# Smaller split-weight and heap pools, with a reordered Strassen weight preparation step

A Trainium2 kernel in Tile, reviewed for correctness before it was run.

## The reference

~~~python
import jax, jax.numpy as jnp
from jax import lax
import numpy as np
D_MODEL = 1024
BATCH = 1
SEQ = 512
DEPTH = 1
GRID_W = 64
CTX_LEN = 256
EPS = 1e-6
N_MOD = 6
SGU_WIDTH = 1024
SGU_CHUNK = 128
SGU_GROUPS = 8
SGU_GROUP_DIM = SGU_WIDTH // SGU_GROUPS
GLA_HEADS = 4
GLA_KEY_DIM = D_MODEL // 2
GLA_VAL_DIM = D_MODEL
GLA_HEAD_K = GLA_KEY_DIM // GLA_HEADS
GLA_HEAD_V = GLA_VAL_DIM // GLA_HEADS
GLA_RANK = 16
GLA_GATE_NORMALIZER = 16.0
GLA_CHUNK = 64
D_FF = 2816
CONV_K = 3
IN_SPLITS = (SGU_WIDTH, SGU_WIDTH, GLA_KEY_DIM, GLA_VAL_DIM, D_MODEL, D_MODEL, GLA_KEY_DIM, GLA_VAL_DIM, 2 * GLA_RANK)
D_IN = sum(IN_SPLITS)
OFF_KVG = sum(IN_SPLITS[:6])
kernel_name = "hybrid_sgu_gla_convglu_prefix_dit"
def _split(z, sizes):
    offs = [int(o) for o in np.cumsum(sizes)[:-1]]
    return jnp.split(z, offs, axis=-1)
def _rms_norm(x, g):
    xf = x.astype(jnp.float32)
    y = xf * lax.rsqrt(jnp.mean(xf * xf, axis=-1, keepdims=True) + EPS)
    return (y * g.astype(jnp.float32)).astype(x.dtype)
def _layer_norm(x, g, b):
    xf = x.astype(jnp.float32)
    mu = jnp.mean(xf, axis=-1, keepdims=True)
    var = jnp.mean(jnp.square(xf - mu), axis=-1, keepdims=True)
    y = (xf - mu) * lax.rsqrt(var + EPS)
    return (y * g.astype(jnp.float32) + b.astype(jnp.float32)).astype(x.dtype)
def _modulate(h, shift, scale):
    return h * (1 + scale) + shift
def _spatial_gating(u, vs, ln_g, ln_b, w_s, b_s):
    bsz, length, _ = u.shape
    n = length // SGU_CHUNK
    vn = _layer_norm(vs, ln_g, ln_b).reshape(bsz, n, SGU_CHUNK, SGU_GROUPS, SGU_GROUP_DIM)
    s = jnp.einsum('gpq,bnqgc->bnpgc', w_s, vn) + b_s.T[:, :, None]
    return u * s.reshape(bsz, length, SGU_WIDTH)
def _heads(a, hd):
    return a.reshape(a.shape[0], a.shape[1], GLA_HEADS, hd).astype(jnp.float32)
def _log_decay(lr, w2, b2):
    z = (lr @ w2 + b2).astype(jnp.float32)
    la = jax.nn.log_sigmoid(z) / GLA_GATE_NORMALIZER
    return la.reshape(lr.shape[0], lr.shape[1], GLA_HEADS, GLA_HEAD_K)
def _gla_direction(q, k, v, log_a, s0):
    bsz, t, h, _ = k.shape
    n = t // GLA_CHUNK
    def chunks(a):
        return a.reshape(bsz, n, GLA_CHUNK, h, a.shape[-1])
    k, v, log_a = chunks(k), chunks(v), chunks(log_a)
    b = jnp.cumsum(log_a, axis=2)
    b_last = b[:, :, -1:]
    k_dec = k * jnp.exp(b_last - b)
    cm = lambda a: jnp.moveaxis(a, 1, 0)
    xs_state = (cm(k_dec), cm(v), cm(jnp.exp(b_last[:, :, 0])))
    if q is None:
        def step_state(s, xs):
            kd, vv, dec = xs
            return dec[..., None] * s + jnp.einsum('bchk,bchv->bhkv', kd, vv), None
        s_final, _ = lax.scan(step_state, s0, xs_state)
        return None, s_final
    q = chunks(q)
    q_dec = q * jnp.exp(b)
    k_inv = k * jnp.exp(-b)
    mask = jnp.tril(jnp.ones((GLA_CHUNK, GLA_CHUNK), dtype=bool))
    scores = jnp.where(mask, jnp.einsum('bnchk,bnshk->bnhcs', q_dec, k_inv), 0.0)
    o_intra = jnp.einsum('bnhcs,bnshv->bnchv', scores, v)
    def step(s, xs):
        qd, kd, vv, dec = xs
        o = jnp.einsum('bchk,bhkv->bchv', qd, s)
        return dec[..., None] * s + jnp.einsum('bchk,bchv->bhkv', kd, vv), o
    s_final, o_inter = lax.scan(step, s0, (cm(q_dec),) + xs_state)
    o = o_intra + jnp.moveaxis(o_inter, 0, 1)
    return o.reshape(bsz, t, h, -1), s_final
def _gla_bidir(q, k, v, lr, w2, b2, s0f, s0b):
    la_f = _log_decay(lr[..., :GLA_RANK], w2[0], b2[0])
    la_b = _log_decay(lr[..., GLA_RANK:], w2[1], b2[1])
    flip = lambda a: None if a is None else a[:, ::-1]
    o_f, s_f = _gla_direction(q, k, v, la_f, s0f)
    o_b, s_b = _gla_direction(flip(q), flip(k), flip(v), flip(la_b), s0b)
    o = None if q is None else o_f + flip(o_b)
    return o, s_f, s_b
def _token_mixer(h, w_in, sgu_ln_g, sgu_ln_b, sgu_w, sgu_b, gla_w2, gla_b2, gla_norm_g,
                 w_br_a, w_br_b, w_o, s0f, s0b):
    z = h @ w_in
    u, vs, q, r, ga, gb, k, v, lr = _split(z, IN_SPLITS)
    a = _spatial_gating(jax.nn.gelu(u, approximate=False), jax.nn.gelu(vs, approximate=False),
                        sgu_ln_g, sgu_ln_b, sgu_w, sgu_b)
    qh = _heads(q, GLA_HEAD_K) * (GLA_HEAD_K ** -0.5)
    o, s_f, s_b = _gla_bidir(qh, _heads(k, GLA_HEAD_K), _heads(v, GLA_HEAD_V), lr, gla_w2, gla_b2, s0f, s0b)
    o = o * lax.rsqrt(jnp.mean(o * o, axis=-1, keepdims=True) + EPS)
    o = o.reshape(h.shape[0], h.shape[1], GLA_VAL_DIM) * gla_norm_g.astype(jnp.float32)
    ob = o.astype(h.dtype) * jax.nn.silu(r)
    merged = jax.nn.sigmoid(ga) * (a @ w_br_a) + jax.nn.sigmoid(gb) * (ob @ w_br_b)
    return merged @ w_o, s_f, s_b
def _context_states(hc, w_in, gla_w2, gla_b2, s0):
    k, v, lr = _split(hc @ w_in[:, OFF_KVG:], IN_SPLITS[6:])
    _, s_f, s_b = _gla_bidir(None, _heads(k, GLA_HEAD_K), _heads(v, GLA_HEAD_V), lr, gla_w2, gla_b2, s0, s0)
    return s_f, s_b
def _conv_ffn(h, rows, w_up, conv_w, conv_b, w_down):
    bsz, length, _ = h.shape
    a, val = _split(h @ w_up, (D_FF, D_FF))
    img = a.reshape(bsz, rows, length // rows, D_FF)
    a = lax.conv_general_dilated(img, conv_w[:, :, None, :], (1, 1), 'SAME',
                                 dimension_numbers=('NHWC', 'HWIO', 'NHWC'),
                                 feature_group_count=D_FF) + conv_b
    return (jax.nn.gelu(a.reshape(bsz, length, D_FF), approximate=False) * val) @ w_down
def setup_inputs(seed: int = 0) -> dict:
    key = jax.random.key(seed)
    ks = jax.random.split(key, 32)
    def nrm(k, shape, scale):
        return jax.random.normal(k, shape, jnp.float32) * scale
    def gain(k, shape):
        return 1.0 + nrm(k, shape, 0.1)
    D = D_MODEL
    return {
        "x": nrm(ks[0], (BATCH, SEQ, D), 1.0),
        "c": nrm(ks[1], (BATCH, D), 1.0),
        "ctx": nrm(ks[2], (BATCH, CTX_LEN, D), 1.0),
        "c_ctx": nrm(ks[3], (D,), 1.0),
        "w_ada": nrm(ks[4], (DEPTH, D, N_MOD * D), 0.5 * D ** -0.5),
        "b_ada": nrm(ks[5], (DEPTH, N_MOD * D), 0.01),
        "norm1_g": gain(ks[6], (DEPTH, D)),
        "norm2_g": gain(ks[7], (DEPTH, D)),
        "w_in": nrm(ks[8], (DEPTH, D, D_IN), D ** -0.5),
        "sgu_ln_g": gain(ks[9], (DEPTH, SGU_WIDTH)),
        "sgu_ln_b": nrm(ks[10], (DEPTH, SGU_WIDTH), 0.01),
        "sgu_w": nrm(ks[11], (DEPTH, SGU_GROUPS, SGU_CHUNK, SGU_CHUNK), 0.5 * SGU_CHUNK ** -0.5),
        "sgu_b": gain(ks[12], (DEPTH, SGU_GROUPS, SGU_CHUNK)),
        "gla_w2": nrm(ks[13], (DEPTH, 2, GLA_RANK, GLA_KEY_DIM), GLA_RANK ** -0.5),
        "gla_b2": nrm(ks[14], (DEPTH, 2, GLA_KEY_DIM), 0.1),
        "gla_norm_g": gain(ks[15], (DEPTH, GLA_VAL_DIM)),
        "w_br_a": nrm(ks[16], (DEPTH, SGU_WIDTH, D), SGU_WIDTH ** -0.5),
        "w_br_b": nrm(ks[17], (DEPTH, GLA_VAL_DIM, D), GLA_VAL_DIM ** -0.5),
        "w_o": nrm(ks[18], (DEPTH, D, D), D ** -0.5),
        "ffn_w_up": nrm(ks[19], (DEPTH, D, 2 * D_FF), D ** -0.5),
        "ffn_conv_w": nrm(ks[20], (DEPTH, CONV_K, CONV_K, D_FF), 1.0 / CONV_K),
        "ffn_conv_b": nrm(ks[21], (DEPTH, D_FF), 0.01),
        "ffn_w_down": nrm(ks[22], (DEPTH, D_FF, D), D_FF ** -0.5),
        "final_norm_g": gain(ks[23], (D,)),
    }
def reference(x, c, ctx, c_ctx, w_ada, b_ada, norm1_g, norm2_g, w_in, sgu_ln_g, sgu_ln_b, sgu_w, sgu_b,
              gla_w2, gla_b2, gla_norm_g, w_br_a, w_br_b, w_o, ffn_w_up, ffn_conv_w, ffn_conv_b,
              ffn_w_down, final_norm_g):
    bsz, seq, _ = x.shape
    rows = seq // GRID_W
    s0 = jnp.zeros((bsz, GLA_HEADS, GLA_HEAD_K, GLA_HEAD_V), jnp.float32)
    for l in range(DEPTH):
        last = l == DEPTH - 1
        sh1x, sc1x, g1x, sh2x, sc2x, g2x = jnp.split((jax.nn.silu(c) @ w_ada[l] + b_ada[l])[:, None, :], N_MOD, axis=-1)
        sh1c, sc1c, g1c, sh2c, sc2c, g2c = jnp.split(jax.nn.silu(c_ctx) @ w_ada[l] + b_ada[l], N_MOD, axis=-1)
        tm = (w_in[l], sgu_ln_g[l], sgu_ln_b[l], sgu_w[l], sgu_b[l], gla_w2[l], gla_b2[l], gla_norm_g[l],
              w_br_a[l], w_br_b[l], w_o[l])
        hc = _modulate(_rms_norm(ctx, norm1_g[l]), sh1c, sc1c)
        if last:
            s_f, s_b = _context_states(hc, w_in[l], gla_w2[l], gla_b2[l], s0)
        else:
            y_c, s_f, s_b = _token_mixer(hc, *tm, s0, s0)
        hx = _modulate(_rms_norm(x, norm1_g[l]), sh1x, sc1x)
        y_x, _, _ = _token_mixer(hx, *tm, s_f, s_b)
        x = x + g1x * y_x
        hx2 = _modulate(_rms_norm(x, norm2_g[l]), sh2x, sc2x)
        x = x + g2x * _conv_ffn(hx2, rows, ffn_w_up[l], ffn_conv_w[l], ffn_conv_b[l], ffn_w_down[l])
        if not last:
            ctx = ctx + g1c * y_c
            hc2 = _modulate(_rms_norm(ctx, norm2_g[l]), sh2c, sc2c)
            ctx = ctx + g2c * _conv_ffn(hc2, 1, ffn_w_up[l], ffn_conv_w[l], ffn_conv_b[l], ffn_w_down[l])
    return _rms_norm(x, final_norm_g)
_drawn_inputs = setup_inputs
def setup_inputs(seed=0):
    import zlib
    import numpy as np
    out = dict(_drawn_inputs(seed))
    spreads = {}
    factors = {'ctx': 4.032,
     'c_ctx': 6.136,
     'b_ada': 5.034,
     'sgu_ln_g': 8.0,
     'sgu_ln_b': 64.0,
     'sgu_b': 4.652,
     'gla_w2': 2.708,
     'gla_b2': 8.0,
     'gla_norm_g': 5.028,
     'ffn_conv_b': 31.983}
    for name, (base, spread) in spreads.items():
        noise = np.random.default_rng([zlib.crc32(name.encode()), seed]).standard_normal(out[name].shape)
        drawn = base * np.exp(spread * noise) if base else spread * noise
        out[name] = __import__('jax').numpy.asarray(drawn.astype(out[name].dtype))
    for name, factor in factors.items():
        out[name] = (out[name] * factor).astype(out[name].dtype)
    return out
~~~

## The kernel before

This version passed the check below.

Parts that the change does not touch are left out, as marked.

~~~python
from contextlib import ExitStack
import concourse.bass as bass
import concourse.tile as tile
from concourse import mybir
from concourse.masks import make_identity
from concourse._compat import with_exitstack
F32 = mybir.dt.float32
F32R = mybir.dt.float32r
BF16 = mybir.dt.bfloat16
U32 = mybir.dt.uint32
AF = mybir.ActivationFunctionType
ALU = mybir.AluOpType
AX = mybir.AxisListType
P = 128
D = 1024
S = 512
LC = 256
KT = 8
NH = 4
FF = 2816
FT = 22
GW = 64
EPS = 1e-6
O_U, O_VS, O_Q, O_R, O_GA, O_GB, O_K, O_V, O_LR = 0, 1024, 2048, 2560, 3584, 4608, 5632, 6144, 7168
HEAP = 44
LATE = 27
AHEAD = 3
@with_exitstack
def backbone_kernel(
    stack: ExitStack,
    tc: tile.TileContext,
    x, c, ctx, c_ctx, w_ada, b_ada, norm1_g, norm2_g, w_in, sgu_ln_g, sgu_ln_b, sgu_w, sgu_b,
    gla_w2, gla_b2, gla_norm_g, w_br_a, w_br_b, w_o, ffn_w_up, ffn_conv_w, ffn_conv_b,
    ffn_w_down, final_norm_g, out,
):
    nc = tc.nc
    V, A, G, T = nc.vector, nc.scalar, nc.gpsimd, nc.tensor
    cp = stack.enter_context(tc.tile_pool(name="cp", bufs=1))
    wp = stack.enter_context(tc.tile_pool(name="wp", bufs=5))
    hp = stack.enter_context(tc.tile_pool(name="hp", bufs=HEAP))
    lp = stack.enter_context(tc.tile_pool(name="lp", bufs=LATE))
    sp = stack.enter_context(tc.tile_pool(name="sp", bufs=8))
    pm = stack.enter_context(tc.tile_pool(name="pm", bufs=4, space=bass.MemoryType.PSUM))
    pg = stack.enter_context(tc.tile_pool(name="pg", bufs=4, space=bass.MemoryType.PSUM))
    cnt = [0]
    def nm(s):
        cnt[0] += 1
        return f"{s}_{cnt[0]}"
    def heap(shape, dt=F32, s="h"):
        return hp.tile(shape, dt, tag="h", name=nm(s))
    def late(shape, dt=F32, s="l"):
        return lp.tile(shape, dt, tag="l", name=nm(s))
    def small(n, s="s"):
        return sp.tile([P, n], F32, tag=f"sm{n}", name=nm(s))
    def mm():
        return pm.tile([P, 512], F32, tag="mm", name=nm("mm"))
    def gl():
        return pg.tile([P, 512], F32, tag="gl", name=nm("gl"))
    def const(shape, s, dt=F32):
        return cp.tile(shape, dt, tag=s, name=s)
    dma = nc.sync.dma_start
    def traced():
        return nc.cur_bb.bb.instructions
    def in_order(start, *engines):
        last = {}
        for i in traced()[start:]:
            e = i.engine
            if e in engines:
                if e in last:
                    tc.add_manual_dep(i, last[e], mybir.DependencyInfo(
                        mybir.DependencyClass.NoSync, mybir.DependencyReason.DATA), reason="in_order")
                last[e] = i.name
    def behind(start, name):
        for i in traced()[start:]:
            tc.add_manual_dep(i, name, mybir.DependencyInfo(
                mybir.DependencyClass.NoSync, mybir.DependencyReason.DATA), reason="behind")
    def table_for(func):
        name = [i.name for i in traced() if i.engine == nc.scalar.engine][-1]
        start = len(traced())
        A.preload_act_table(func)
        behind(start, name)
    ident = const([P, P], "ident")
    make_identity(nc, ident)
    ones = const([P, P], "ones")
    G.memset(ones, 1.0)
    maskf = const([P, P], "maskf")
    G.affine_select(out=maskf, in_=ones, pattern=[[1, P]], base=0, channel_multiplier=-1,
                    compare_op=ALU.is_ge, fill=0.0)
    maskb = const([P, P], "maskb")
    G.affine_select(out=maskb, in_=ones, pattern=[[-1, P]], base=0, channel_multiplier=1,
                    compare_op=ALU.is_ge, fill=0.0)
    eps_t = const([P, 1], "eps_t")
    G.memset(eps_t, EPS)
    one_t = const([P, 1], "one_t")
    G.memset(one_t, 1.0)
    masks = (maskf.bitcast(U32), maskb.bitcast(U32))
    r8 = lambda ap: ap.rearrange("(a p) -> a p", p=P)
    adma = nc.scalar.dma_start
    A.preload_act_table_set("natural_log_exp_and_others")
    rows_a = late([72, P], s="rows")
    for o, ap in ((0, c[0]), (8, c_ctx), (16, norm1_g[0]), (24, b_ada[0])):
        adma(rows_a[o:o + ap.shape[0] // P, :], r8(ap))
    def tok_load(ap, n, pool):
        tiles = []
        for t in range(n):
            pair = [pool([P, 512], s="xin") for _ in range(2)]
            for hf in range(2):
                dma(pair[hf], ap[t * P:(t + 1) * P, hf * 512:(hf + 1) * 512])
            tiles.append(pair)
        return tiles
    START = len(traced())
    xin = tok_load(x[0], 4, heap)
    specs, loads, last_load = [], [], {}
    def raw_tile(kn, n):
        return wp.tile([P, kn, n], F32, tag="raw", name=nm("raw"), bufs=4)
    def split_new(raw, kn, n):
        wh = wp.tile([P, kn, n], F32R, tag="wh", name=nm("wh"))
        wl = wp.tile([P, kn, n], F32R, tag="wl", name=nm("wl"))
        A.copy(wh, raw)
        V.tensor_tensor(wl, raw, wh.bitcast(F32), op=ALU.subtract)
        return wh, wl
    def w_cols(w, c0, n=P, k0=0, kn=KT, scaled=False):
        ap = w[k0 * P:(k0 + kn) * P, c0:c0 + n].rearrange("(k p) c -> p k c", p=P)
        held = []
        def load():
            held.append(raw_tile(kn, n))
            dma(held[0], ap)
            last_load["cols"] = traced()[-1].name
        def split():
            if not scaled:
                return split_new(held.pop(), kn, n)
            raw = held.pop()
            wh = wp.tile([P, kn, n], F32R, tag="wh", name=nm("wh"))
            wl = wp.tile([P, kn, n], F32R, tag="wl", name=nm("wl"))
            for kk in range(kn):
                g_ = gng[:, k0 + kk:k0 + kk + 1]
                A.mul(wh[:, kk, :], raw[:, kk, :], g_)
                V.scalar_tensor_tensor(wl[:, kk, :], raw[:, kk, :], g_, wh[:, kk, :].bitcast(F32), op0=ALU.mult,
                                       op1=ALU.subtract)
            return wh, wl
        loads.append((len(specs), load))
        specs.append(split)
    def w_wide(w, scaled=False):
        for hf in range(2):
            for k in range(KT // 2):
                w_cols(w, hf * 512, 512, 2 * k, 2, scaled)
    def w_strassen(w, c0, add_b12=False, low_first=False):
        base = len(specs)
        blk = lambda kh, nh, j: w[(4 * kh + 2 * j) * P:(4 * kh + 2 * j + 2) * P, c0 + nh * 512:c0 + nh * 512 + 512]
        raws = {}
        tt = [None, None]
        def load_raw(name, kh, nh, j):
            def load():
                raws[name, j] = raw_tile(2, 512)
                dma(raws[name, j], blk(kh, nh, j).rearrange("(k p) c -> p k c", p=P))
                last_load[name] = traced()[-1].name
            return load
        def add_rows(j, kh, nh):
            for kk in range(2):
                G.dma_start(tt[j][kk], blk(kh, nh, j)[kk * P:(kk + 1) * P, :], accum_op=ALU.add)
        def load_b12(j):
            def load():
                load_raw("b12", 0, 1, j)()
                if add_b12:
                    G.dma_start(raws["b12", j], blk(0, 0, j).rearrange("(k p) c -> p k c", p=P), accum_op=ALU.add)
            return load
        def load_t(j):
            def load():
                tt[j] = [(late if low_first else heap)([P, 512], s="tt") for _ in range(2)]
                start = len(traced())
                for kk in range(2):
                    dma(tt[j][kk], blk(1, 1, j)[kk * P:(kk + 1) * P, :])
                if low_first:
                    behind(start, last_load["cols"])
                add_rows(j, 0, 1)
            return load
        def split_t(j):
            wh = wp.tile([P, 2, 512], F32R, tag="wh", name=nm("wh"))
            wl = wp.tile([P, 2, 512], F32R, tag="wl", name=nm("wl"))
            for kk in range(2):
                A.copy(wh[:, kk, :], tt[j][kk])
                V.tensor_tensor(wl[:, kk, :], tt[j][kk], wh[:, kk, :].bitcast(F32), op=ALU.subtract)
            return wh, wl
        def split_raw(name, j):
            return lambda: split_new(raws.pop((name, j)), 2, 512)
        def split_t2(j):
            def split():
                r11, r12 = raws["b11k", j], raws["b12", j]
                for kk in range(2):
                    V.tensor_tensor(tt[j][kk], tt[j][kk], r11[:, kk, :], op=ALU.add)
                w = split_t(j)
                raws.pop(("b11k", j))
                if not add_b12:
                    V.tensor_tensor(r12, r12, r11, op=ALU.add)
                add_rows(j, 1, 0)
                return w
            return split
        def split_b11(j):
            def split():
                raws["b11k", j] = raws["b11", j]
                return split_new(raws.pop(("b11", j)), 2, 512)
            return split
        js = range(2)
        b21, t1 = [split_raw("b21", j) for j in js], [split_raw("b12", j) for j in js]
        t4 = [lambda j=j: split_t(j) for j in js]
        specs.extend([split_b11(j) for j in js] + [(lambda j=j: split_t(j)) for j in js] + [split_t2(j) for j in js] +
                     (t1 + t4 + b21 if low_first else b21 + t1 + t4) + [split_raw("b22", j) for j in js])
        for o, fs in ((0, [load_raw("b11", 0, 0, j) for j in js]), (2, [load_t(j) for j in js]),
                      (4, [load_b12(j) for j in js]),
                      (10 if low_first else 6, [load_raw("b21", 1, 0, j) for j in js]),
                      (12 if low_first else 10, [load_raw("b22", 1, 1, j) for j in js])):
            loads.extend((base + o + j, fs[j]) for j in js)
    wi = w_in[0]
    for h in range(1, NH):
        if h > 1:
            w_cols(wi, O_V + h * 256, 256, 0, 4)
            w_cols(wi, O_V + h * 256, 256, 4, 4)
        for hh in ((1, 2), (3,), ())[h - 1]:
            w_cols(wi, O_K + hh * P)
            w_cols(wi, O_Q + hh * P)
    for hf in range(2):
        for k in range(KT // 2):
            w_cols(wi, O_VS + hf * 512, 512, 2 * k, 2)
    for j in range(KT):
        w_cols(wi, O_U + j * P)
    w_wide(w_br_a[0])
    w_strassen(wi, O_GA)
    w_strassen(wi, O_GB)
    w_strassen(wi, O_R)
    w_wide(w_br_b[0], scaled=True)
    w_strassen(w_o[0], 0, True, True)
    for f in range(FT):
        w_cols(ffn_w_up[0], f * P)
        w_cols(ffn_w_up[0], FF + f * P)
    splits = {}
    pos = [0, 0, 0]
    def stream_load(upto):
        while pos[0] < len(loads) and loads[pos[0]][0] < upto:
            loads[pos[0]][1]()
            pos[0] += 1
    def stream_split(upto):
        while pos[1] < min(upto, len(specs)):
            i = pos[1]
            stream_load(i + 1)
            splits[i] = specs[i]()
            pos[1] += 1
    def weights(lead=1, ahead=AHEAD):
        i = pos[2]
        pos[2] += 1
        stream_split(i + 1 + lead)
        stream_load(i + 1 + ahead)
        return splits.pop(i)
    GROUPS = (1, 1, 1, 1, 2, 2)
    NG = len(GROUPS)
    G0 = [sum(GROUPS[:i]) for i in range(NG)]
    fv = [tuple(wp.tile([P, 2, 512], dt, tag=tag, name=nm(tag), **kw)
                for tag, dt, kw in (("raw", F32, dict(bufs=4)), ("wh", F32R, {}), ("wl", F32R, {})))
          for _ in range(4)]
    fqk = []
    w_lr = late([P, KT, 32], s="w_lr")
    adma(w_lr, wi[:, O_LR:O_LR + 32].rearrange("(k p) c -> p k c", p=P))
    def ada_load(g):
        wa = []
        cg = GROUPS[g] * P
        nk = 512 // cg
        for kp in range(KT // nk):
            for kind in range(2):
                t_ = (heap if g in (3, 4) else late)([P, nk, cg], s="wa")
                c0 = kind * D + G0[g] * P
                dma(t_, w_ada[0, kp * nk * P:(kp + 1) * nk * P, c0:c0 + cg].rearrange("(k p) c -> p k c", p=P))
                wa.append(t_)
        return wa
    def first_load(i):
        rows = lambda c0, n: wi[2 * i * P:(2 * i + 2) * P, c0:c0 + n].rearrange("(k p) c -> p k c", p=P)
        dma(fv[i][0], rows(O_V, 512))
        raw = heap([P, 2, 2, P], s="qkraw")
        for j, c0 in enumerate((O_Q, O_K)):
            dma(raw[:, j], rows(c0, P))
        fqk.append((raw, late([P, 2, 2, P], F32R, s="qkh"), late([P, 2, 2, P], F32R, s="qkl")))
    was = {0: ada_load(0)}
    first_load(0)
    was[1] = ada_load(1)
    was[2] = ada_load(2)
    first_load(1)
    was[3] = ada_load(3)
    was[4] = ada_load(4)
    first_load(2)
    was[5] = ada_load(5)
    first_load(3)
    cin = tok_load(ctx[0], 2, late)
    in_order(START, nc.sync.engine)
    rows_b = late([40, P], s="rows")
    for o, ap in ((0, norm2_g[0]), (8, sgu_ln_g[0]), (16, sgu_ln_b[0]), (24, gla_norm_g[0])):
        G.dma_start(rows_b[o:o + 8, :], r8(ap))
    G.dma_start(rows_b[32:40, :], gla_b2[0].rearrange("d (h p) -> (d h) p", p=P))
    w2r = []
    for d in range(2):
        raw = late([96, 512], s="w2r")
        G.memset(raw, 0.0)
        for m in range(3):
            G.dma_start(raw[32 * m + 16 * d:32 * m + 16 * d + 16, :], gla_w2[0, d])
        w2r.append(raw)
    bg = []
    def tick(n=1):
        for _ in range(n):
            while bg:
                try:
                    next(bg[0])
                    break
                except StopIteration:
                    bg.pop(0)
    def drain():
        while bg:
            tick()
    def split_act(src, n=512, s="a", lo_pool=heap, hi_pool=heap, eng=None):
        hi = hi_pool([P, n], F32R, s=s + "h")
        lo = lo_pool([P, n], F32R, s=s + "l")
        (eng or V.tensor_copy)(hi, src)
        V.tensor_tensor(lo, src, hi.bitcast(F32), op=ALU.subtract)
        return hi, lo
    def prod_k(ps, w, acts, k, c0, n):
        wh, wl = w
        ah, al = acts[k]
        for i, (a, b) in enumerate(((wh, ah), (wh, al), (wl, ah))):
            T.matmul(ps, a[:, k, :], b[:, c0:c0 + n], start=(k == 0 and i == 0), stop=(k == KT - 1 and i == 2))
    def prod_cm(ps, w, acts, c0=0, n=512):
        for k in range(KT):
            prod_k(ps, w, acts, k, c0, n)
    def prods_cm(pss, ws, acts, c0, n, then=None):
        for k in range(KT):
            ah, al = acts[k]
            steps = [(u, z) for u in range(len(ws)) for z in range(3)]
            if k == 0:
                steps.sort(key=lambda uz: uz[1])
            for u, z in steps:
                wh, wl = ws[u]
                a, b = ((wh, ah), (wl, ah), (wh, al))[z]
                T.matmul(pss[u], a[:, k, :], b[:, c0:c0 + n], start=(k == 0 and z == 0), stop=(k == KT - 1 and z == 2))
            if then:
                then(k)
    def prod_tm(ps, w2, acts, t):
        for k in range(KT):
            wh, wl = w2[k // 4]
            ah, al = acts[k]
            for i, (a, b) in enumerate(((ah, wh), (ah, wl), (al, wh))):
                T.matmul(ps, a[:, t * P:(t + 1) * P], b[:, k % 4, :], start=(k == 0 and i == 0),
                         stop=(k == KT - 1 and i == 2))
    def wide_step(ps, w, acts, t, k):
        wh, wl = w
        ah, al = acts(k, t)
        for i, (a, b) in enumerate(((ah, wh), (ah, wl), (al, wh))):
            T.matmul(ps, a, b[:, k % 2, :], start=(k == 0 and i == 0), stop=(k == KT - 1 and i == 2))
    def of_cols(acts):
        return lambda k, t: [z[:, t * P:(t + 1) * P] for z in acts[k]]
    def of_blocks(acts):
        return lambda k, t: [z[:, (k % 4) * P:(k % 4 + 1) * P] for z in acts[t, k // 4]]
    def wide_half(hf, pss, acts, done, step, lead=4, ahead=AHEAD):
        for k2 in range(KT // 2):
            w = weights(1, ahead)
            for kk in range(2):
                for t in range(4):
                    wide_step(pss[t], w, acts, t, 2 * k2 + kk)
                step()
            if k2:
                stream_split(pos[2] + min(k2 + 1, lead))
        for t in range(4):
            done(hf, t, pss[t])
    def wide_tm(acts, done, step, order=(0, 1, 2, 3)):
        wide_half(0, [mm() for _ in range(4)], acts, done, step)
        ws = [weights() for _ in range(KT // 2)]
        for t in order:
            ps = (mm if t != order[0] else gl)()
            for k in range(KT):
                wide_step(ps, ws[k // 2], acts, t, k)
            done(1, t, ps)
            step()
            step()
    def wide_kk(acts, done, step):
        wide_half(0, [mm() for _ in range(4)], acts, done, step, 2)
        wide_half(1, [gl() for _ in range(4)], acts, done, step, 2, 6)
    def strassen(acts, done, step, low_first=False):
        def prod(ps, name, again):
            for j in range(2):
                wh, wl = weights(3, 6)
                for t in range(2):
                    for kk in range(2):
                        ah, al = acts(name, 2 * j + kk, t)
                        first = j == 0 and kk == 0 and not again
                        for i, (a, b) in enumerate(((ah, wh), (ah, wl), (al, wh))):
                            T.matmul(ps[t], a, b[:, kk, :], start=(first and i == 0),
                                     stop=(j == 1 and kk == 1 and i == 2), skip_group_check=again)
                step()
        pair = lambda pool: [pool() for _ in range(2)]
        a = pair(mm)
# ... lines 395 to 408 left out
        def c11():
            prod(a, "a12", True)
            for t in range(2):
                done(0, t, a[t], 1.0)
        if not low_first:
            c11()
        prod(c, "s1", True)
# ... lines 416 to 479 left out
    def norm_tiles(tiles, then):
        n = len(tiles)
        ss = [small(2, "ss") for _ in range(n)]
        todo = [(t, hf) for t in range(n) for hf in range(2)]
        sq = lambda: norm_sq(tiles[todo[0][0]], todo[0][1], ss[todo.pop(0)[0]]) if todo else None
        vr = [None] * n
        sq()
# ... lines 487 to 496 left out
    STRICT = len(traced())
# ... lines 498 to 520 left out
    def ada_dot(g):
        cg = GROUPS[g] * P
        wa = was.pop(g)
        nk = 512 // cg
        aps = gl()
# ... lines 526 to 585 left out
    QS = float(P) ** -0.5
# ... lines 587 to 644 left out
    AT = {0: 1, 1: 0, 2: 1, 3: 1, 4: 0}
    for k in range(KT):
# ... lines 647 to 682 left out
        if k % 4 == 3:
            lr_part(lrp, fx, k - 3)
    k1 = splits.pop(0)
    pos[2] = 1
    kps = gl()
# ... lines 688 to 712 left out
    def zc_head(h):
        S_ = heads[h]
# ... lines 715 to 725 left out
    def zc_tail(h):
        S_ = heads[h]
        l, m = S_.pop("zc")
        A.activation(l, l, AF.Exp, scale=-1.0)
        A.activation(l, l, AF.Ln, bias=one_t)
# ... lines 731 to 739 left out
    def zx_head(h):
        S_ = heads[h]
# ... lines 742 to 756 left out
    def zx_tail(h):
        S_ = heads[h]
        lx, mx = S_.pop("zx")
        for t_ in lx:
            A.activation(t_, t_, AF.Exp, scale=-1.0)
# ... lines 762 to 786 left out
    def step_decay(h):
        S_ = heads[h]
        kx, qx, kc = kxs.pop(h), qxs.pop(h), kcs.pop(h)
        v4 = lambda ap: ap.rearrange("p (i t) -> p i t", i=4)
        S_["q"], S_["k"] = [], []
# ... lines 792 to 806 left out
    def step_transpose(h):
        S_ = heads[h]
# ... lines 809 to 824 left out
    def step_scores(h):
        S_ = heads[h]
# ... lines 827 to 839 left out
    def step_s0(h):
        S_ = heads[h]
# ... lines 842 to 854 left out
    def step_u(h, n0, n1):
        S_ = heads[h]
# ... lines 857 to 867 left out
    def step_o(h, part):
        S_ = heads[h]
# ... lines 870 to 882 left out
    def hook():
        if hooks:
            f = hooks.pop(0)
            f[0](*f[1:])
    kcs = {}
# ... lines 888 to 1009 left out
    def ada2(kinds):
# ... lines 1011 to 1028 left out
        for (ah, al), (kind, j, _) in zip(parts, todo_):
# ... lines 1030 to 1036 left out
            else:
                t_ = heap([P, 4, P], s="dg")
                V.tensor_tensor(t_, ps.rearrange("p (b r) -> p b r", b=4),
                                ident.unsqueeze(1).to_broadcast([P, 4, P]), op=ALU.mult)
                if kind not in cols:
                    cols[kind] = const([P, 8], "col_" + kind)
                V.reduce_sum(cols[kind][:, j * 4:j * 4 + 4], t_, axis=AX.X)
# ... lines 1044 to 1069 left out
    for j in range(KT):
# ... lines 1071 to 1074 left out
        A.activation(ug, ps, AF.Gelu)
        if prev is not None:
            sgu_part(*prev)
        prev = (j, ug)
# ... lines 1079 to 1130 left out
    def do(n=1):
        for _ in range(n):
            if todo:
                todo.pop(0)()
    def br_a_done(hf, t, ps):
        br[t][hf] = late([P, 512], s="br")
# ... lines 1137 to 1162 left out
    def o_scale():
        if scale_todo:
            t, hf = scale_todo.pop(0)
            os_[t][hf] = late([P, 512], s="os")
            for q in range(2):
# ... lines 1168 to 1190 left out
    def mg_turn(t, hf):
# ... lines 1192 to 1201 left out
        def go():
# ... lines 1203 to 1216 left out
            elif t > 1:
                split("a22", ps)
                d, q = mf.pop(("a21", u)), mf["a11", u]
                V.tensor_tensor(d, ps, d, op=ALU.subtract)
                V.tensor_tensor(q, q, d, op=ALU.add)
                split("s2", q, -1.0)
                split("s1", d)
            else:
                split("a12", ps)
                q = mf.pop(("a11", u))
                V.tensor_tensor(q, q, ps, op=ALU.subtract)
                split("s4", q)
# ... lines 1229 to 1250 left out
    def x1_load():
        start = len(traced())
        for t in range(4):
# ... lines 1254 to 1258 left out
            x1.append(row)
        behind(start, last_load["b12"])
    ss2 = const([P, 4, 2], "ss2")
    h2 = [(heap([P, S], F32R, s="h2h"), heap([P, S], F32R, s="h2l")) for _ in range(KT)]
# ... lines 1263 to 1273 left out
    def norm2_part(hf, k2):
# ... lines 1275 to 1281 left out
        for kk in range(2):
# ... lines 1283 to 1288 left out
            A.activation(fk, pk, AF.Identity, bias=bm2[:, k:k + 1], scale=am2[:, k:k + 1])
            if not on_act:
                V.tensor_copy(hh, fk)
            V.tensor_tensor(hl, fk, hh.bitcast(F32), op=ALU.subtract)
# ... lines 1293 to 1318 left out
    def low_norm():
        sq = [(0, 0), (0, 1), (1, 0), (1, 1)]
        root = []
        for k2 in range(4):
# ... lines 1323 to 1326 left out
            if k2:
                for hf, t in ([], sq[:2], sq[2:3], sq[3:])[k2]:
                    wo_sq(hf, t, tmps.pop((hf, t)))
        root = [norm2_root(t) for t in range(2)]
        norm2_xs((0, 1), root)
# ... lines 1332 to 1395 left out
    NP = FT // 2
# ... lines 1397 to 1399 left out
    def d_raw(kind, p):
# ... lines 1401 to 1404 left out
        else:
            t_ = wp.tile([P, 2, 512], F32, tag="raw", name=nm("raw"), bufs=4)
# ... lines 1407 to 1416 left out
    def d_pair():
        return tuple(wp.tile([P, 2, 512], F32R, tag=tag, name=nm(tag)) for tag in ("wh", "wl"))
# ... lines 1419 to 1422 left out
    def x_prep(p):
        d_load(2 * p + 7)
        ra, b22 = dq.pop(("ra", p)), dq["b22", p]
        t2[p] = heap([P, 512], s="t2")
        w = d_pair()
# ... lines 1428 to 1437 left out
    def t_prep(kind, ps_):
        w = d_pair()
        for j, p in enumerate(ps_):
            src = dq.pop(("b22", p)) if kind == "t3" else t2[p]
            split_into(w[0][:, j, :], w[1][:, j, :], src)
        return w
# ... lines 1444 to 1449 left out
    def rb_prep(p):
        d_load(2 * NP + p + 3)
        t4_sums(p + 4)
        rb = dq.pop(("rb", p))
        w = d_pair()
        split_into(*w, rb)
# ... lines 1456 to 1473 left out
    NX = len(units)
# ... lines 1475 to 1477 left out
    TAIL = groups[-2][0]
    tw = {}
    LEAD = 2
# ... lines 1481 to 1580 left out
    MAIN = len(units) - 5
# ... lines 1582 to 1631 left out
_INS = ['x', 'c', 'ctx', 'c_ctx', 'w_ada', 'b_ada', 'norm1_g', 'norm2_g', 'w_in', 'sgu_ln_g', 'sgu_ln_b', 'sgu_w',
        'sgu_b', 'gla_w2', 'gla_b2', 'gla_norm_g', 'w_br_a', 'w_br_b', 'w_o', 'ffn_w_up', 'ffn_conv_w', 'ffn_conv_b',
        'ffn_w_down', 'final_norm_g']
_OUTS = [((1, 512, 1024), 'float32')]
def kernel(**inputs):
# ... lines 1637 to 1643 left out
    for name in _INS:
        a = _np.ascontiguousarray(inputs[name])
        arrays[f"in_{name}_dram"] = a
        args.append(nc.dram_tensor(f"in_{name}_dram", a.shape, _mybir.dt.from_np(a.dtype), kind="ExternalInput").ap())
    for i, (shape, dtype) in enumerate(_OUTS):
        dt = _mybir.dt.from_np(_np.dtype(dtype))
        args.append(nc.dram_tensor(f"out_{i}_dram", shape, dt, kind="ExternalOutput").ap())
# ... lines 1651 to 1656 left out
~~~

## The change

The change gives back SBUF. The split-weight pool drops from five to four rotating `wh`/`wl` slots, and the general 2 KiB heap drops from 44 slots to 43. In `split_t2` the sum that turns B12 into B11+B12 now runs before the T2 sum and its split, so the retained B11 block has its last reader sooner and its `raw` slot can go back to the load stream earlier. The arithmetic is meant to stay the same.

~~~diff
--- before.py
+++ after.py
@@ -21,9 +21,9 @@
 FT = 22
 GW = 64
 EPS = 1e-6
 O_U, O_VS, O_Q, O_R, O_GA, O_GB, O_K, O_V, O_LR = 0, 1024, 2048, 2560, 3584, 4608, 5632, 6144, 7168
-HEAP = 44
+HEAP = 43
 LATE = 27
 AHEAD = 3
 @with_exitstack
 def backbone_kernel(
@@ -35,9 +35,9 @@
 ):
     nc = tc.nc
     V, A, G, T = nc.vector, nc.scalar, nc.gpsimd, nc.tensor
     cp = stack.enter_context(tc.tile_pool(name="cp", bufs=1))
-    wp = stack.enter_context(tc.tile_pool(name="wp", bufs=5))
+    wp = stack.enter_context(tc.tile_pool(name="wp", bufs=4))
     hp = stack.enter_context(tc.tile_pool(name="hp", bufs=HEAP))
     lp = stack.enter_context(tc.tile_pool(name="lp", bufs=LATE))
     sp = stack.enter_context(tc.tile_pool(name="sp", bufs=8))
     pm = stack.enter_context(tc.tile_pool(name="pm", bufs=4, space=bass.MemoryType.PSUM))
@@ -184,15 +184,14 @@
         def split_raw(name, j):
             return lambda: split_new(raws.pop((name, j)), 2, 512)
         def split_t2(j):
             def split():
-                r11, r12 = raws["b11k", j], raws["b12", j]
+                r11, r12 = raws.pop(("b11k", j)), raws["b12", j]
+                if not add_b12:
+                    V.tensor_tensor(r12, r12, r11, op=ALU.add)
                 for kk in range(2):
                     V.tensor_tensor(tt[j][kk], tt[j][kk], r11[:, kk, :], op=ALU.add)
                 w = split_t(j)
-                raws.pop(("b11k", j))
-                if not add_b12:
-                    V.tensor_tensor(r12, r12, r11, op=ALU.add)
                 add_rows(j, 1, 0)
                 return w
             return split
         def split_b11(j):
~~~

## The check

The check is the build for the chip, then a run in the instruction-level simulator with its race detector on. The run must end, and the outputs must be finite and agree with the reference within bounds. The ways it can end:

A. it passes
B. a data race: two accesses to the same memory (SBUF, PSUM or DRAM) that nothing orders, a PSUM bank conflict among them
C. a semaphore race: a wait that different increments can meet, or an increment or clear that is not ordered with a wait and can change what the wait sees
D. deadlock or hang: instructions wait on each other for ever, whether the build finds the cycle, the simulator stops, or the run times out
E. NaN or inf turns up in an output or on the way
F. wrong values: finite, but they differ from the reference by more than the check allows
G. a read of memory that was never written or still holds another tile's data, or an access out of bounds
H. the build refuses the kernel: no space, an operand or instruction that the hardware rules do not allow, or a check of the builder such as low-precision accumulation
I. the chip stops the program with an error

## The review, before the run

**Values in `split_t2`.** The old code read `r11` into `tt[j][kk]`, split, then updated `r12`. The new code updates `r12` first. `r12 += r11` touches neither `tt` nor `r11`, and the `tt` sums do not read `r12`. `add_rows(j, 1, 0)` still follows `split_t(j)`, so T2 is split before B21 is accumulated. `raws.pop(("b11k", j))` runs earlier, but the local `r11` keeps the handle. The `b12` load has target `base + 4 + j`, so `stream_load(i + 1)` has issued it before this spec. The result is numerically identical.

**Races, semaphores, PSUM.** Tile derives the waits for data from the accesses that it sees. No shape, dtype, start flag or bank assignment changes. Fewer slots only add waits.

**Space.** `wh` and `wl` tiles are 4 KiB per partition, so one slot fewer of each frees 8 KiB. One heap slot frees 2 KiB. The footprint shrinks.

**Slot counts for `wh`/`wl`, now 4 each.** `raw` keeps its explicit `bufs=4`.

- `strassen`: `weights(3, 6)` splits through `i+3`. Specs `i..i+3` are live, which is four. The slot needed belongs to `i-1`, whose matmuls are already traced. This is safe but has less lead.
- `wide_half`, `lead=4`: at `k2 = 3` four upcoming specs are split after the current spec's matmuls are traced. Four suffice.
- `wide_tm`: `ws = [weights() for _ in range(KT // 2)]` holds four. The fourth call, with `lead=1`, runs `stream_split(i + 2)` and splits a fifth, all before any matmul reading `ws` is traced. Five slots fitted exactly. With four, the fifth `A.copy(wh, raw)` waits for `ws[0]`, which is read until the last `t`. This resolves if later work may overtake that copy on ScalarE and VectorE. An ordering chain there, with PE work in `step()` depending on those engines, would close a cycle.
- Opening phase: `fv` takes four `wh` and four `wl` slots for V of heads 0 and 1. The stream never reloads those columns, because `O_V` specs appear only for `h > 1`. The context needs the same V weights, and `cin` is loaded last, after `first_load(3)`. The x products already appear to fill PSUM during the k loop: probably four `mm` for V, plus q, k, `lrp` and the ada tile in `gl`. The context V products therefore very likely come after the loop, so `fv` stays live past it.

The line after the loop is `k1 = splits.pop(0)`, so spec 0 has been split by then. That is a fifth `wh`/`wl` pair while four are held. It fits five slots exactly. With four, K1's split waits for `fv[0]` to be released, and that waits for the context V matmuls, which are traced later.

Reordering might rescue this, but two things oppose it. `kps = gl()` is presumably first written by the K1 product, and later `gl` tiles must be first written after it. If the context transposes or projections use `gl`, they wait on K1. The helper `in_order` also exists to chain an engine in traced order, and `STRICT = len(traced())` marks a start just before this phase. If PE is in that chain, K1's matmuls precede the context V matmuls and the cycle is certain. The elided lines hide the call.

**FFN.** `d_pair` uses the same tags with `LEAD = 2`, and a `tw` store may hold extra tail weights. The live count cannot be seen, so this is a further risk.

**Heap at 43.** `h2` alone pins 16 slots beside activations and T tiles. The peak is hidden, so this is a smaller risk of the same kind.

**Uninitialised reads, NaN.** Nothing new. Each slot is rewritten before it is read.

**Least trusted place.** `bufs=4` on `wp` against `fv` plus `k1`, then the five-deep `wide_tm`. A slot cycle would be found at build time.

A 0.31, B 0.01, C 0.01, D 0.61, E 0.01, F 0.02, G 0.01, H 0.02, I 0.00

Forecast: D.

## The result

The version deadlocked.

~~~text
DeadlockException: Deadlock detected!
Tile raw_248_1140 (needed by I-1141, InstDMACopy from kernel.py::127) is waiting for a slot of tag 'raw' of pool 'wp' (bufs=4); all of that tag's slots are held by raw_179_770, raw_241_1126, raw_244_1132, raw_247_1138.
Tile wh_180_772 (needed by I-774, InstTensorCopy from kernel.py::119) is waiting for a slot of tag 'wh' of pool 'wp' (bufs=4); all of that tag's slots are held by wh_11_114, wh_14_117, wh_17_120, wh_20_123.
If the tiles on a line above must be live at the same time, raise bufs= for their tag or give some of them another tag.
  line 1650, in kernel: with _tile.TileContext(nc) as tc:
~~~

## The repair

A later version passed the same check. Against the failing version:

~~~diff
--- before.py
+++ after.py
@@ -16,33 +16,33 @@
 S = 512
 LC = 256
 KT = 8
 NH = 4
 FF = 2816
 FT = 22
 GW = 64
 EPS = 1e-6
 O_U, O_VS, O_Q, O_R, O_GA, O_GB, O_K, O_V, O_LR = 0, 1024, 2048, 2560, 3584, 4608, 5632, 6144, 7168
-HEAP = 43
+HEAP = 44
 LATE = 27
 AHEAD = 3
 @with_exitstack
 def backbone_kernel(
     stack: ExitStack,
     tc: tile.TileContext,
     x, c, ctx, c_ctx, w_ada, b_ada, norm1_g, norm2_g, w_in, sgu_ln_g, sgu_ln_b, sgu_w, sgu_b,
     gla_w2, gla_b2, gla_norm_g, w_br_a, w_br_b, w_o, ffn_w_up, ffn_conv_w, ffn_conv_b,
     ffn_w_down, final_norm_g, out,
 ):
     nc = tc.nc
     V, A, G, T = nc.vector, nc.scalar, nc.gpsimd, nc.tensor
     cp = stack.enter_context(tc.tile_pool(name="cp", bufs=1))
-    wp = stack.enter_context(tc.tile_pool(name="wp", bufs=4))
+    wp = stack.enter_context(tc.tile_pool(name="wp", bufs=5))
     hp = stack.enter_context(tc.tile_pool(name="hp", bufs=HEAP))
     lp = stack.enter_context(tc.tile_pool(name="lp", bufs=LATE))
     sp = stack.enter_context(tc.tile_pool(name="sp", bufs=8))
     pm = stack.enter_context(tc.tile_pool(name="pm", bufs=4, space=bass.MemoryType.PSUM))
     pg = stack.enter_context(tc.tile_pool(name="pg", bufs=4, space=bass.MemoryType.PSUM))
     cnt = [0]
     def nm(s):
         cnt[0] += 1
         return f"{s}_{cnt[0]}"
~~~

## Which parts matter

Each of these was run through the same check:

- only the part of the repair at lines 25 to 25 (from `HEAP = 43`) of the failing version: deadlocked, as before
- only the part of the repair at lines 39 to 39 (from `wp = stack.enter_context(tc.tile_pool(name="wp", bufs=4))`) of the failing version: deadlocked ("DeadlockException: Deadlock detected! / Tile mx_325_1454 (needed by I-1455, InstTensorScalarPtr from kernel.py::752) is waiting for a slot of tag 'h' of pool 'hp' (bufs=43); all of that tag's slots are held by hch_199_858, hch_203_876, hch_207_894, hch_211_912, hcl_200_859, hcl_204_877, hcl_208_895, hcl_212_913, hxh_122_416, hxh_135_479, hxh_140_522, hxh_145_577, hxh_153_635, hxh_155_644, hxh_161_709, hxh_163_718, hxl_123_417, hxl_136_480, hxl_141_523, hxl_146_578, hxl_154_636, hxl_156_645, hxl_162_710, hxl_164_719, kc_240_1124, kc_275_1278, kq_213_921, ")

## Why

Two pools were made too small, each by one slot. The cause is `wp` going from `bufs=5` to `bufs=4` and `HEAP` going from 44 to 43. Either one alone stops the build.

**The printed message.** Counting lines in the failing version, kernel.py::119 is `A.copy(wh, raw)` in `split_new`, and kernel.py::127 is `dma(held[0], ap)` in the load of `w_cols`.

The four holders `wh_11`, `wh_14`, `wh_17` and `wh_20` come first in code order. Their names are three apart, which fits the list that builds `fv`: it makes a raw, a `wh` and a `wl` tile in each of four trips. They fill all four `wh` slots.

The waiter `wh_180_772` comes later. Tiles of one tag are first written in code order, and all four slots still hold `fv`, so `wh_180` is the fifth `wh` tile. `stream_split` starts at `specs[0]`, so this is the split of spec 0, K for head 1, the weights taken by `k1 = splits.pop(0)`. Its copy, I-774, cannot start until an `fv` tile is released, and that needs all of that tile's readers.

The numbers in the two messages place K1's split in the code. It follows `hxh_163_718`, the last `hxh` tile listed, and precedes `hch_199_858`, the first `hch` tile listed. By their names these are the x and context activations. If context V products read `fv`, as the names and the missing head 0 and 1 V reload suggest, they are traced after the copy that waits for `fv`'s slots.

The `raw` line follows from this. `raw_179` is held because I-774, one of its two readers in `split_new`, has not run. `raw_241`, `raw_244` and `raw_247` are later loads whose splits need `wh` tiles that come after `wh_180`. The DMA into `raw_248` then finds no slot.

**The second shortage.** With `bufs=5` restored and `HEAP = 43` kept, `wh_180` has a fifth slot to take, and the printed part of the message names I-1455 instead of I-774. There `mx_325_1454` waits for a slot of tag `h` with all 43 taken. The printed list shows eight `hxh`, eight `hxl`, four `hch` and four `hcl` tiles, and then `kc` and `kq` tiles before it is cut off. All the holders listed have lower numbers than `mx_325`, so they precede it in code order. The first message does not mention this shortage.

**The repair.** Both lines are needed. Restoring only `HEAP = 44` deadlocks as before, and restoring only `bufs=5` moves the deadlock to the heap. Together they give K1's split a fifth pair and `mx_325` a slot. That cures the fault, because the tiles held at once now fit. It also gives up the saving of about 10 KiB per partition: 4 KiB each for `wh` and `wl`, and 2 KiB of heap.

The reorder in `split_t2` has nothing to do with the failure. The repair leaves it in place and the version passes.

**Not settled.** The left-out lines hide which readers keep `fv` and the heap tiles live, and which edge keeps those readers from running ahead of the waiting instruction. A chain from `in_order` and the first-write order of the `gl` tag are both possible. No run isolates whether later phases, such as `wide_tm`, would also fail with four slots.

## On a chip

No harm reaches a chip, because the message comes from the build under `TileContext` and no program is produced. This rests on the tool message; it shows every slot of the waiting tags held. Whether another order of the same work would have fitted in the smaller pools is not shown.

## The review in hindsight

The review was right, and it named the first wait. The deciding step was counting `fv` as four `wh`/`wl` pairs still held when spec 0 is split for `k1 = splits.pop(0)`, which makes a fifth pair that "fits five slots exactly". The message shows exactly that holder set and that waiter for `wh`; it does not list `wl`.

The ordering argument that followed, through `kps = gl()` and `STRICT`, was offered as a possibility, and the runs neither confirm nor refute it.

One real flaw is the heap. It was called "a smaller risk of the same kind" and judged by the 16 `h2` slots. The run with `bufs=5` alone shows that 43 heap slots deadlock as well, at a tile named `mx`, with the holders listed being x and context activations and `kc`/`kq` tiles rather than `h2`. The left-out lines hid the exact peak, so the miss is one of weight, not of a visible line.

## What to carry to other kernels

When a rotating pool loses a slot, list the tiles of each tag held across the phase boundary and add the next one that the code first writes. If that makes one more than `bufs`, ask whether the holders' last readers come later in code order than the waiting write. Check every shrunk pool separately, because the first deadlock message can hide a second shortage, as it did here. A default `bufs` on a pool also changes every tag that does not set its own, here both `wh` and `wl`.
